# Hybrid layer step: attention, gated convolution, memory and paged-cache decode

A Trainium2 kernel in Tile, and a series of changes to it. Each change is traced through the code, then its result is given.

The kernel cuts its weight matrices into `pieces`; a standard piece is loaded by SP, split by S and V into a high and a low half in `std_conv`, and multiplied by T in `std_mm` as three products into banks of the 4-buffer `acc` pool. The activations `xhl` are made once by `x_make`, which transposes the loaded input through `ps` banks and splits it in the same way. Smaller work, such as the attention heads, the paged decode, the convolution and the final normalisation, runs as generators on the two chains of `side`, a few steps between matmul groups. SBUF tiles share slots by tag (`slot` 17, `kt` 3, `raw` 3, `whl` 3), so when all slots of a tag are held, a new tile waits until an older tile of its tag has had its last read. The main loop evacuates the previous piece, converts up to two pieces ahead, loads beyond that, and then issues the piece's matmuls.

## The inputs

The reference program's inputs, by name, type and shape:

~~~text
x_prompt: float32 [1, 512, 2048]
x_sample: float32 [8, 4, 2048]
mem_prompt: float32 [1, 256, 2048]
cache_k: float32 [1, 80, 128, 4, 128]
cache_v: float32 [1, 80, 128, 4, 128]
cache_logf: float32 [1, 80, 128, 4]
cache_mem_k: float32 [1, 8, 256, 4, 128]
cache_mem_v: float32 [1, 8, 256, 4, 128]
state_conv: float32 [1, 8, 30, 512]
page_table: int32 [8, 8]
w_in: float32 [1, 2048, 14340]
w_mem_k: float32 [1, 2048, 512]
w_mem_v: float32 [1, 2048, 512]
ln_v_g: float32 [1, 512]
ln_v_b: float32 [1, 512]
w_s: float32 [1, 4, 128, 128]
b_s: float32 [1, 4, 128]
w_dw: float32 [1, 31, 512]
b_dw: float32 [1, 512]
ln_c_g: float32 [1, 512]
ln_c_b: float32 [1, 512]
w_pw: float32 [1, 512, 512]
b_pw: float32 [1, 512]
b_f: float32 [1, 4]
w_branch: float32 [1, 4, 512, 2048]
w_out: float32 [1, 2048, 2048]
ln_g: float32 [1, 2048]
ln_b: float32 [1, 2048]
~~~

## The kernel

This version passes the check below. Parts that the changes do not touch are left out, as marked.

~~~python
from contextlib import ExitStack
import concourse.bass as bass
import concourse.tile as tile
from concourse import mybir
from concourse._compat import with_exitstack
F32 = mybir.dt.float32
F32R = mybir.dt.float32r
I32 = mybir.dt.int32
AF = mybir.ActivationFunctionType
ALU = mybir.AluOpType
AX = mybir.AxisListType
D = 2048
BW = 512
KT = D // 128
HALF = 272
NB = 8
NPG = 8
EPS = 1e-5
ALPHA = 2.0 ** 0.25
QS = 128.0 ** -0.5
NEG = -1e30
U_A, V_A, G_A, A_B, B_B, G_B, Q_C, K_C, V_C, F_C = [i * BW for i in range(10)]
G_C = F_C + 4
Q_M = G_C + BW
G_M = Q_M + BW
GATE = G_M + BW
class Side:
    def __init__(self):
        self.q = ([], [])
        self.post = []
    def add(self, gen, chain):
        self.q[chain].append(gen)
        return gen
    def later(self, f):
        self.post.append(f)
    def flush(self):
        while self.post:
            self.post.pop(0)()
    def _run(self, c):
        try:
            return next(self.q[c][0])
        except StopIteration:
            self.q[c].pop(0)
    def step(self, n):
        n = list(n)
        for i in range(max(n)):
            for c in range(2):
                if i < n[c] and self.q[c] and self._run(c):
                    n[c] = 0
    def finish(self, *gens):
        for g in gens:
            for c in range(2):
                while g in self.q[c]:
                    self._run(c)
                    self.flush()
class Piece:
    def __init__(self, **kw):
        self.steps = (2, 1)
        self.after = None
        self.evac = None
        self.__dict__.update(kw)
@with_exitstack
def hybrid_step(ctx: ExitStack, tc: tile.TileContext, I, O):
    nc = tc.nc
    V, S, G, T, SP = nc.vector, nc.scalar, nc.gpsimd, nc.tensor, nc.sync
    const = ctx.enter_context(tc.tile_pool(name="const", bufs=1))
    big = ctx.enter_context(tc.tile_pool(name="big", bufs=1))
    acc_p = ctx.enter_context(tc.tile_pool(name="acc", bufs=4, space=bass.MemoryType.PSUM))
    ps_p = ctx.enter_context(tc.tile_pool(name="ps", bufs=4, space=bass.MemoryType.PSUM))
    cnt = [0]
    def nm(p):
        cnt[0] += 1
        return f"{p}{cnt[0]}"
    def slot(shape, dt=F32, n="slot"):
        return big.tile(shape, dt, tag="slot", bufs=17, name=nm(n))
    def kt_t(shape, dt=F32, n="kt"):
        return big.tile(shape, dt, tag="kt", bufs=3, name=nm(n))
    def s2(shape, dt=F32, n="s2"):
        return big.tile(shape, dt, tag="s2", bufs=4, name=nm(n))
    def st(shape, dt=F32, n="st"):
        return big.tile(shape, dt, tag="st", bufs=8, name=nm(n))
    def ps():
        return ps_p.tile([128, 512], F32, tag="ps", name=nm("ps"))
    def accb():
        return acc_p.tile([128, 512], F32, tag="acc", name=nm("acc"))
    def ct(shape, dt=F32, n="c"):
        return const.tile(shape, dt, name=nm(n))
    w_in = I["w_in"][0]
    w_branch = I["w_branch"][0]
    w_out = I["w_out"][0]
    xp = I["x_prompt"][0]
    xs = I["x_sample"].rearrange("b t c -> (b t) c")
    memp = I["mem_prompt"][0]
    ck = I["cache_k"][0].rearrange("n p h d -> (n p) (h d)")
# ... lines 95 to 97 left out
    cmv = I["cache_mem_v"][0]
    side = Side()
    ident = ct([128, 128], n="ident")
    caus = ct([128, 128], n="caus")
    blku = ct([32, 32], n="blku")
    expd = ct([32, 128], n="expd")
    mnew = ct([128, 32], n="mnew")
    mhead = ct([128, 4], n="mhead")
    vsC = ct([64, 512], n="vsC")[32:64]
    ncr = ct([128, 256], F32R, n="ncr")
    nsel = ct([128, 2, 4], F32R, n="nsel")
    idx = big.tile([128, 64], I32, tag="ph", bufs=1, name="idx")
    stats = ct([128, 40], n="stats")
    bf8 = ct([8, 1], n="bf8")
    eps = ct([128, 1], n="eps")
    lf = ct([128, 5, 4], n="lf")
    cq = ct([128, 4, 4], n="cq")
    def tri(out, n, sign, op, fill):
        G.affine_select(out=out, in_=out, pattern=[[sign, n]], base=0, channel_multiplier=-sign,
                        compare_op=op, fill=fill)
    def consts_first():
        G.memset(ident, 0.0)
        G.affine_select(out=ident, in_=ident, pattern=[[-1, 128]], base=0, channel_multiplier=1,
                        compare_op=ALU.not_equal, fill=1.0)
    def consts_rest():
        pf = st([128, 1], n="pf")
        G.iota(pf, pattern=[[0, 1]], base=0, channel_multiplier=1, allow_small_or_imprecise_dtypes=True)
        G.dma_start(out=idx, in_=I["page_table"].rearrange("b g -> (b g)").partition_broadcast(128))
        V.tensor_scalar(out=idx, in0=idx, scalar1=128.0, scalar2=pf, op0=ALU.mult, op1=ALU.add)
        G.memset(eps, EPS)
        V.memset(bf8, 0.0)
        G.dma_start(out=bf8[0:4], in_=I["b_f"].rearrange("o h -> h o"))
        G.memset(caus, 0.0)
        tri(caus, 128, -1, ALU.is_ge, NEG)
        G.memset(blku, 1.0)
        tri(blku, 32, 1, ALU.is_ge, 0.0)
        G.affine_select(out=blku, in_=blku, pattern=[[-4, 8], [0, 4]], base=0, channel_multiplier=1,
                        compare_op=ALU.is_ge, fill=0.0)
        V.tensor_copy(out=expd.rearrange("p (h y) -> p h y", h=4), in_=blku.unsqueeze(1).to_broadcast([32, 4, 32]))
        V.tensor_reduce(out=mhead, in_=ident.rearrange("p (h y) -> p h y", h=4), axis=AX.X, op=ALU.add)
        V.memset(ncr.bitcast(F32), 0.0)
        V.memset(nsel.bitcast(F32), 0.0)
        for r in range(0, 128, 32):
            V.tensor_copy(out=nsel[r:r + 32, r // 64], in_=ident[r:r + 32, r:r + 4])
    def t_mnew():
        for _ in range(6):
            yield
        b = ps()
        T.transpose(b[:, 0:32], expd, ident[0:32, 0:32])
        V.tensor_scalar(out=mnew, in0=b[:, 0:32], scalar1=-1.0, scalar2=-NEG, op0=ALU.add, op1=ALU.mult)
        yield
    def t_cconv():
        w = s2([124, 128], n="wdwr")
        G.dma_start(out=w, in_=I["w_dw"][0].rearrange("j (c p) -> (j c) p", p=128))
        c = s2([16, 128], n="cstr")
        for i, k in enumerate(("b_dw", "ln_c_g", "ln_c_b", "b_pw")):
            G.dma_start(out=c[4 * i:4 * i + 4], in_=I[k].rearrange("o (c p) -> (o c) p", p=128))
        for _ in range(4):
            yield
        b = ps()
        T.transpose(b[:, 0:124], w, ident[0:124, 0:124])
        T.transpose(b[:, 128:144], c, ident[0:16, 0:16])
        t = big.tile([128, 140], F32, tag="ph", bufs=1, name="wdwc")
        V.tensor_copy(out=t[:, 0:124], in_=b[:, 0:124])
        V.tensor_copy(out=t[:, 124:140], in_=b[:, 128:144])
        B["wdw"] = t[:, 0:124].rearrange("p (j c) -> p j c", j=31)
        B["cst"] = t[:, 124:140]
        yield
    xhl = [None] * 4
    xraw = [None] * 4
    def x_load(kg):
        a = slot([128, 4, 512], n="xr")
        b = kt_t([16, 2, 512], n="xsr")
        SP.dma_start(out=a, in_=xp[:, kg * 512:(kg + 1) * 512].rearrange("(j p) c -> p j c", p=128))
        SP.dma_start(out=b, in_=xs[:, kg * 512:(kg + 1) * 512].rearrange("(j p) c -> p j c", p=16))
        xraw[kg] = (a, b)
    def split(hi, lo, src):
        S.activation(out=hi, in_=src, func=AF.Copy)
        V.tensor_tensor(out=lo, in0=src, in1=hi.bitcast(F32), op=ALU.subtract)
    def split_later(hi, lo, src):
        S.activation(out=hi, in_=src, func=AF.Copy)
        side.later(lambda: V.tensor_tensor(out=lo, in0=src, in1=hi.bitcast(F32), op=ALU.subtract))
    def x_make(kg):
        a, b = xraw[kg]
        h = slot([128, 4, 2, HALF], F32R, n="xh")
        l = slot([128, 4, 2, HALF], F32R, n="xl")
        for k in range(4):
            for hf in range(2):
                p = ps()
                for j in range(2):
                    T.transpose(p[:, j * 128:(j + 1) * 128], a[:, 2 * hf + j, k * 128:(k + 1) * 128], ident)
                T.transpose(p[:, 256:272], b[:, hf, k * 128:(k + 1) * 128], ident[0:16, 0:16])
                split(h[:, k, hf, :], l[:, k, hf, :], p[:, 0:HALF])
        xhl[kg] = (h, l)
    pieces = []
    def std_load(p):
        p.raw = big.tile([128, 4, 256], F32, tag="raw", bufs=3, name=nm("raw"))
        SP.dma_start(out=p.raw, in_=p.src.rearrange("(k p) c -> p k c", p=128))
    def std_conv(p):
        p.w = big.tile([128, 2, 4, 256], F32R, tag="whl", bufs=3, name=nm("whl"))
        split_later(p.w[:, 0], p.w[:, 1], p.raw)
    def std_mm(p):
        mv = p.mov()
        for c in range(2):
            side.step(p.steps)
            if p.first:
                p.st[c] = [accb() for _ in p.parts]
            for k in range(4):
                for wp, mp in ((0, 0), (0, 1), (1, 0)):
                    for i, (lo, hi) in enumerate(p.parts):
                        T.matmul(out=p.st[c][i][:, 0:hi - lo], lhsT=p.w[:, wp, k, c * 128:(c + 1) * 128],
                                 rhs=mv[mp][:, k, lo:hi],
                                 start=p.first and k == 0 and wp == 0 and mp == 0,
                                 stop=p.last and k == 3 and wp == 1)
            side.flush()
        if p.last:
            p.later = evac_col(p, 0)
    def evac_col(p, c):
        return [p.fn(c, i, p.st[c][i][:, 0:hi - lo]) for i, (lo, hi) in enumerate(p.parts)]
    def std_evac(p):
        for f in p.later + evac_col(p, 1):
            if f:
                f()
    def add_pair(src, movs, fn, done=None, parts=((0, HALF), (HALF, 2 * HALF)), steps=(2, 1), after=None):
        s = {}
        n = len(movs)
        for g in range(n):
            p = Piece(src=src[g * 512:(g + 1) * 512], mov=movs[g], first=g == 0, last=g == n - 1, st=s, fn=fn,
                      load=std_load, conv=std_conv, mm=std_mm, parts=parts, steps=steps)
            if after:
                p.after = after[g]
            if p.last:
                def ev(p=p):
                    std_evac(p)
                    if done:
                        done()
                p.evac = ev
            pieces.append(p)
    def flat(hl):
        return [t.rearrange("p k x y -> p k (x y)") for t in hl]
    xmov = [lambda kg=kg: flat(xhl[kg]) for kg in range(4)]
    def add_proj(col, fn, done=None, **kw):
        for m in range(2):
            add_pair(w_in[:, col + m * 256:col + (m + 1) * 256], xmov,
                     lambda c, hf, a, m=m: fn(2 * m + c, hf, a), done if m == 1 else None, **kw)
    def tcols(j):
        return j // 2, (j % 2) * 128
    B = {}
    def blk(n):
        B[n] = slot([128, 4, 2, HALF], n=n)
        return B[n]
    def lazy(n):
        return B[n] if n in B else blk(n)
    tasks = {}
    def ev_qc(c, hf, a):
        S.activation(out=lazy("qc")[:, c, hf, :], in_=a, func=AF.Copy, scale=QS)
    def ev_kc(c, hf, a):
        V.tensor_copy(out=lazy("kc")[:, c, hf, :], in_=a)
    def ev_vc(c, hf, a):
        S.activation(out=lazy("vcT")[:, c, hf, :], in_=a, func=AF.Copy)
    def tok_major(src, j, bank):
        n = 32 if j == 4 else 128
        if j == 4:
            sm = s2([128, 4, 32], n="sm")
            G.tensor_copy(out=sm.rearrange("p c (x y) -> p c x y", x=2), in_=src[:, :, :, 256:272])
        for c in range(4):
            if j == 4:
                i = sm[:, c, :]
            else:
                hf, o = tcols(j)
                i = src[:, c, hf, o:o + 128]
            T.transpose(bank[0:n, c * 128:(c + 1) * 128], i, ident)
    def t_kout():
        for j in range(5):
            n = 32 if j == 4 else 128
            b = ps()
            tok_major(B["kc"], j, b)
            s = s2([128, 512], n="ko")
            S.activation(out=s[0:n], in_=b[0:n], func=AF.Copy)
            SP.dma_start(out=O["ks"] if j == 4 else O["kp"][j * 128:(j + 1) * 128], in_=s[0:n])
            yield
    def t_vtok():
        B["vt"] = slot([128, 4, 512], n="vt")
        for j in range(5):
            n = 32 if j == 4 else 128
            b = ps()
            tok_major(B["vcT"], j, b)
            d = vsC if j == 4 else B["vt"][:, j, :]
            V.tensor_copy(out=d, in_=b[0:n])
            SP.dma_start(out=O["vs"] if j == 4 else O["vp"][j * 128:(j + 1) * 128], in_=d)
            yield
    def f_load(p):
        p.raw = big.tile([128, 16, 4], F32, tag="raw", bufs=3, name=nm("raw"))
        SP.dma_start(out=p.raw, in_=w_in[:, F_C:F_C + 4].rearrange("(k p) c -> p k c", p=128))
    def f_conv(p):
        p.w = big.tile([128, 16, 8], F32R, tag="whl", bufs=3, name=nm("whl"))
        split(p.w[:, :, 0:4], p.w[:, :, 4:8], p.raw)
    def f_mm(p):
        p.acc = [accb(), accb()]
        for kt in range(KT):
            for mp in range(2):
                for hf in range(2):
                    T.matmul(out=p.acc[hf][0:8, 0:HALF], lhsT=p.w[:, kt, :],
                             rhs=xhl[kt // 4][mp][:, kt % 4, hf, :], start=kt == 0 and mp == 0,
                             stop=kt == KT - 1 and mp == 1)
        side.flush()
    def f_evac(p):
        zf = kt_t([8, 2, HALF], n="zf")
        for hf in range(2):
            V.tensor_scalar(out=zf[:, hf, :], in0=p.acc[hf][0:8, 0:HALF], scalar1=bf8, scalar2=None, op0=ALU.add)
        tasks["f"] = side.add(t_f(zf), 1)
    def t_f(zf):
        zs = s2([8, 2, 16], n="zs")
# ... lines 311 to 313 left out
        for j in range(4):
            hf, o = tcols(j)
            T.transpose(b[:, j * 8:j * 8 + 8], zf[:, hf, o:o + 128], ident[0:8, 0:8])
        T.transpose(b[0:32, 32:40], zs.rearrange("p x y -> p (x y)"), ident[0:8, 0:8])
        z, a, e, u, l, m = [st([128, 5, 4], n="f" + k) for k in "zaeulm"]
        V.memset(z, 0.0)
        for q, r in ((128, slice(0, 4)), (32, slice(4, 5))):
# ... lines 321 to 323 left out
        yield
        V.tensor_scalar(out=a, in0=z, scalar1=-1.0, scalar2=None, op0=ALU.mult)
        V.tensor_tensor(out=a, in0=a, in1=z, op=ALU.max)
        S.activation(out=e, in_=a, func=AF.Exp, scale=-1.0)
        V.tensor_scalar(out=u, in0=e, scalar1=1.0, scalar2=None, op0=ALU.add)
        S.activation(out=l, in_=u, func=AF.Ln)
        yield
# ... lines 331 to 370 left out
    def softmax(P, groups=1):
        nmx = st([128, 2], n="nmx")
        rs = st([128, 2], n="rs")
        V.tensor_reduce(out=nmx[:, 0:groups], in_=P, axis=AX.X, op=ALU.max, negate=True)
        for g in range(groups):
            S.activation(out=P[:, g], in_=P[:, g], func=AF.Exp, bias=nmx[:, g:g + 1], accum_out=rs[:, g:g + 1])
        def scale():
            V.reciprocal(out=rs[:, 0:groups], in_=rs[:, 0:groups])
            for g in range(groups):
                V.tensor_scalar(out=P[:, g], in0=P[:, g], scalar1=rs[:, g:g + 1], scalar2=None, op0=ALU.mult)
        return scale
    def t_attn_c():
# ... lines 383 to 385 left out
        def st_s(h, qt):
# ... lines 387 to 397 left out
            P = s2([128, 512], n="P")
# ... lines 399 to 404 left out
        def st_t(h, qt):
            n = (qt + 1) * 128
            P = Ps.pop((h, qt))[0]
            b = ps()
            for i in range(qt + 1):
                T.transpose(b[:, i * 128:(i + 1) * 128], P[:, i * 128:(i + 1) * 128], ident)
            PT = s2([128, 512], n="PT")
            S.activation(out=PT[:, 0:n], in_=b[:, 0:n], func=AF.Copy)
            PTs[h, qt] = PT
        def st_v(h, qt):
            hf, o = tcols(qt)
            PT = PTs.pop((h, qt))
            b = ps()
            for i in range(qt + 1):
                T.matmul(out=b[:, 0:128], lhsT=vt[:, i, h * 128:(h + 1) * 128], rhs=PT[:, i * 128:(i + 1) * 128],
                         start=i == 0, stop=i == qt)
            V.tensor_copy(out=q[:, h, hf, o:o + 128], in_=b[:, 0:128])
# ... lines 422 to 434 left out
    PGS = ((7, 6, 5, 4, 3, 2, 1, 0), (7, 6, 5, 4))
    def t_decode(q, npg, load_k, load_v, fox):
# ... lines 437 to 441 left out
        L = kt_t([128, tot], n="L")
# ... lines 443 to 452 left out
        def qk(kt, kc, b):
            if b == 0:
                bank[0] = ps()
            for h in range(4):
                T.matmul(out=bank[0][32 * h:32 * h + 32, 0:nk], lhsT=Qz[:, b * 128 + h * 32:b * 128 + h * 32 + 32],
                         rhs=kt[:, h, :], start=b == 0, stop=b == 7)
            if b == 7:
                V.tensor_copy(out=L[:, kc * nk:(kc + 1) * nk], in_=bank[0][:, 0:nk])
# ... lines 461 to 550 left out
        PT = slot([128, npg, 8, 32], n="PTs")
# ... lines 552 to 573 left out
        def final(g, Oa):
            b = ps()
            for h in range(4):
                T.matmul(out=b[:, h * 16:(h + 1) * 16], lhsT=Oa[:, h * 128:(h + 1) * 128],
                         rhs=ident.rearrange("p (b z) -> p b z", b=4)[:, :, 4 * h:4 * h + 4], start=True, stop=not fox)
                if fox:
                    T.matmul(out=b[:, h * 16:(h + 1) * 16], lhsT=vsC[:, h * 128:(h + 1) * 128],
                             rhs=PnT[:, h * 32 + 16 * g:h * 32 + 16 * g + 16], start=False, stop=True)
            V.tensor_copy(out=q[:, :, g, 256:272], in_=b[:, 0:64].rearrange("p (h x) -> p h x", h=4))
# ... lines 583 to 601 left out
        yield
    def gpage(dst, src, b, pg):
        j = b * NPG + pg
        G.indirect_dma_start(out=dst, out_offset=None, in_=src,
                             in_offset=bass.IndirectOffsetOnAxis(ap=idx[:, j:j + 1], axis=0))
    def gather_k(kc, b):
        t = slot([128, 4, 512], n="kr")
        for pg in range(4):
            gpage(t[:, pg], ck, b, kc * 4 + pg)
        return t
    def gather_v(g, pg):
        t = slot([128, 4, 512], n="vr")
        for j in range(4):
            gpage(t[:, j], cv, 4 * g + j, pg)
        return t
    def mload_k(kc, b):
        t = slot([128, 2, 512], n="mkr")
        SP.dma_start(out=t, in_=cmk[b].rearrange("(g p) h d -> p g (h d)", p=128))
        return t
    def mload_v(g, pg):
        t = slot([128, 4, 512], n="mvr")
        SP.dma_start(out=t, in_=cmv[4 * g:4 * g + 4, pg * 128:(pg + 1) * 128].rearrange("b p h d -> p b (h d)"))
        return t
    def ev_qm(c, hf, a):
        S.activation(out=lazy("qm")[:, c, hf, :], in_=a, func=AF.Copy, scale=QS)
    mem = {}
    def m_load(p):
        p.raw = big.tile([128, 2, 512], F32, tag="raw", bufs=3, name=nm("raw"))
        SP.dma_start(out=p.raw, in_=p.src.rearrange("(k p) c -> p k c", p=128))
        if p.wi == 0:
            if p.kp == 0:
                mem["ring"] = slot([128, 4, 2, 256], n="mr")
            t = mem["ring"][:, p.kp % 4]
            SP.dma_start(out=t, in_=memp[:, p.kp * 256:(p.kp + 1) * 256].rearrange("(j p) c -> p j c", p=128))
            mem["r", p.kp] = t
    def m_conv(p):
        p.w = big.tile([128, 2, 2, 512], F32R, tag="whl", bufs=3, name=nm("whl"))
# ... lines 639 to 684 left out
    def t_attn_m():
# ... lines 686 to 688 left out
        def st_s(h, hf):
            b = ps()
            for j in range(2):
                T.matmul(out=b[:, j * 256:(j + 1) * 256], lhsT=q[:, h, hf, j * 128:(j + 1) * 128],
                         rhs=mkv[:, h * 256:(h + 1) * 256], start=True, stop=True)
            P = s2([128, 512], n="P")
            V.tensor_copy(out=P, in_=b)
            Ps[h, hf] = (P, softmax(P.rearrange("p (g n) -> p g n", g=2), 2))
        def st_t(h, hf):
            P = Ps.pop((h, hf))[0]
            b = ps()
            for m in range(2):
                for j in range(2):
                    T.transpose(b[:, (2 * m + j) * 128:(2 * m + j + 1) * 128],
                                P[:, j * 256 + m * 128:j * 256 + (m + 1) * 128], ident)
            PT = s2([128, 512], n="PT")
            S.activation(out=PT, in_=b, func=AF.Copy)
            PTs[h, hf] = PT
        def st_v(h, hf):
            PT = PTs.pop((h, hf))
            b = ps()
            for m in range(2):
                T.matmul(out=b[:, 0:256], lhsT=mkv[:, 1024 + m * 512 + h * 128:1024 + m * 512 + (h + 1) * 128],
                         rhs=PT[:, m * 256:(m + 1) * 256], start=m == 0, stop=m == 1)
            V.tensor_copy(out=q[:, h, hf, 0:256], in_=b[:, 0:256])
# ... lines 714 to 726 left out
    def ev_gate(n, br, wait=()):
        tmp = {}
        def fn(c, hf, a):
            if br not in B:
                side.finish(*[tasks[t] for t in wait])
                B[br] = (slot([128, 4, 2, HALF], F32R, n="bh"), slot([128, 4, 2, HALF], F32R, n="bl"))
            if c % 2 == 0 and hf == 0:
# ... lines 734 to 737 left out
            def rest():
                V.tensor_tensor(out=sg, in0=sg, in1=B[n][:, c, hf, :], op=ALU.mult)
                split(B[br][0][:, c, hf, :], B[br][1][:, c, hf, :], sg)
            return rest
        return fn
    hacc = [None] * 4
    def add_gates(i, br, first, afters=None):
        for m in range(8):
            sgs = {}
            def ev_sig(c, hf, a, sgs=sgs):
                if not sgs:
                    sgs[0] = kt_t([128, 2, 2, HALF], n="gs")
                S.activation(out=sgs[0][:, c, hf, :], in_=a, func=AF.Sigmoid)
            def ev_prod(c, hf, a, sgs=sgs, m=m):
                mt = 2 * m + c
                if hacc[mt // 4] is None:
                    hacc[mt // 4] = slot([128, 4, 2, HALF], n="h")
                hd = hacc[mt // 4][:, mt % 4, hf, :]
                s = sgs[0][:, c, hf, :]
                if first:
                    V.tensor_tensor(out=hd, in0=a, in1=s, op=ALU.mult)
                else:
                    V.tensor_tensor(out=s, in0=a, in1=s, op=ALU.mult)
                    G.tensor_tensor(out=hd, in0=hd, in1=s, op=ALU.add)
# ... lines 762 to 764 left out
    def ev_va(c, hf, a):
        S.activation(out=lazy("va")[:, c, hf, :], in_=a, func=AF.Gelu_apprx_tanh)
    def ev_ua(c, hf, a):
        S.activation(out=lazy("ua")[:, c, hf, :], in_=a, func=AF.Gelu_apprx_tanh)
# ... lines 769 to 846 left out
    def ev_ab(c, hf, a):
        S.activation(out=lazy("ab")[:, c, hf, :], in_=a, func=AF.Copy)
# ... lines 849 to 861 left out
    def t_b():
# ... lines 863 to 876 left out
        for c in range(4):
            T.transpose(b[0:30, c * 128:(c + 1) * 128], hb[:, c, 512:542], ident)
        o = s2([30, 512], n="cvo")
        S.activation(out=o, in_=b[0:30], func=AF.Copy)
        SP.dma_start(out=O["cvp"], in_=o)
        yield
        for g in range(2):
            b = ps()
            hc = s2([128, 4, 120], n="hc")
            for c in range(4):
                G.tensor_copy(out=hc[:, c].rearrange("p (b i) -> p b i", b=4), in_=hs[:, c, 4 * g:4 * g + 4, 4:34])
                T.transpose(b[0:120, c * 128:(c + 1) * 128], hc[:, c], ident)
            o = s2([120, 512], n="cvo")
            S.activation(out=o, in_=b[0:120], func=AF.Copy)
            SP.dma_start(out=O["cvs"].rearrange("b i c -> (b i) c")[g * 120:(g + 1) * 120], in_=o)
            yield
        y = blk("yb")
        ys = s2([128, 4, 8, 4], n="ys")
        for t in range(4):
            tmp = kt_t([128, 4, 8, 31], n="cvt")
            G.tensor_tensor(out=tmp, in0=hs[:, :, :, t:t + 31],
                            in1=wdw.rearrange("p j c -> p c j").unsqueeze(2).to_broadcast([128, 4, 8, 31]), op=ALU.mult)
            V.tensor_reduce(out=ys[:, :, :, t], in_=tmp, axis=AX.X, op=ALU.add)
            yield
        for c in range(4):
            V.tensor_scalar(out=y[:, c, :, 256:272], in0=ys[:, c].rearrange("p (x b) t -> p x (b t)", x=2),
                            scalar1=cst[:, c:c + 1], scalar2=None, op0=ALU.add)
        yield
        for c in range(4):
            yv = y[:, c, :, 0:256]
            for j in range(31):
                hv = hb[:, c, j:j + 512].rearrange("p (x t) -> p x t", x=2)
                if j == 0:
                    V.tensor_scalar(out=yv, in0=hv, scalar1=wdw[:, 0, c:c + 1], scalar2=cst[:, c:c + 1], op0=ALU.mult,
                                    op1=ALU.add)
                else:
                    V.scalar_tensor_tensor(out=yv, in0=hv, scalar=wdw[:, j, c:c + 1], in1=yv, op0=ALU.mult,
                                           op1=ALU.add)
# ... lines 915 to 920 left out
        for hf in range(2):
            yv = y[:, :, hf, :]
            b = ps()
            for c in range(4):
                T.matmul(out=b[:, 0:HALF], lhsT=jn, rhs=y[:, c, hf, :], start=c == 0, stop=c == 3)
            V.tensor_tensor(out=yv, in0=yv, in1=b[:, 0:HALF].unsqueeze(1).to_broadcast([128, 4, HALF]),
                            op=ALU.subtract)
            sq = kt_t([128, 4, HALF], n="sq")
            S.activation(out=sq, in_=yv, func=AF.Square)
            yield
            b = ps()
            for c in range(4):
                T.matmul(out=b[:, 0:HALF], lhsT=jn, rhs=sq[:, c, :], start=c == 0, stop=c == 3)
            r = s2([128, HALF], n="rs")
            S.activation(out=r, in_=b[:, 0:HALF], func=AF.Sqrt, bias=eps)
            V.reciprocal(out=r, in_=r)
            rs.append(r)
            yield
        B["yhl"] = (slot([128, 4, 2, HALF], F32R, n="yh"), slot([128, 4, 2, HALF], F32R, n="yl"))
        for hf in range(2):
            yv = y[:, :, hf, :]
            G.tensor_tensor(out=yv, in0=yv, in1=rs[hf].unsqueeze(1).to_broadcast([128, 4, HALF]), op=ALU.mult)
            for c in range(4):
                z = y[:, c, hf, :]
                s = s2([128, HALF], n="ysg")
                S.activation(out=s, in_=z, func=AF.Sigmoid, scale=cst[:, 4 + c:5 + c], bias=cst[:, 8 + c:9 + c])
                V.tensor_scalar(out=z, in0=z, scalar1=cst[:, 4 + c:5 + c], scalar2=cst[:, 8 + c:9 + c], op0=ALU.mult,
                                op1=ALU.add)
                G.tensor_tensor(out=z, in0=z, in1=s, op=ALU.mult)
                split(B["yhl"][0][:, c, hf, :], B["yhl"][1][:, c, hf, :], z)
                yield
    def ev_gb(c, hf, a):
        sg = s2([128, HALF], n="sg")
        S.activation(out=sg, in_=a, func=AF.Sigmoid)
        V.tensor_tensor(out=lazy("gb")[:, c, hf, :], in0=a, in1=sg, op=ALU.mult)
    def ev_pw(c, hf, a):
        if "brB" not in B:
            B["brB"] = (slot([128, 4, 2, HALF], F32R, n="bh"), slot([128, 4, 2, HALF], F32R, n="bl"))
        o = s2([128, HALF], n="pw")
        V.scalar_tensor_tensor(out=o, in0=a, scalar=B["cst"][:, 12 + c:13 + c], in1=B["gb"][:, c, hf, :], op0=ALU.add,
                               op1=ALU.mult)
        split(B["brB"][0][:, c, hf, :], B["brB"][1][:, c, hf, :], o)
    hhl = [None] * 4
    OPARTS = ((0, 288), (288, 544))
    def h_split(i):
        def go():
            hhl[i] = (slot([128, 4, 544], F32R, n="hh"), slot([128, 4, 544], F32R, n="hl"))
            for lo, n, hf, o in ((0, HALF, 0, 0), (HALF, 16, 1, 256), (288, 256, 1, 0)):
                split(hhl[i][0][:, :, lo:lo + n], hhl[i][1][:, :, lo:lo + n], hacc[i][:, :, hf, o:o + n])
        return go
    hmov = [lambda i=i: hhl[i] for i in range(4)]
    fin = {}
    def fin_load(g):
        fin["x", g] = [slot([128, D], n="xa") for _ in range(3 - g)]
        for j in range(2):
            SP.dma_start(out=fin["x", g][j], in_=xp[(2 * g + j) * 128:(2 * g + j + 1) * 128])
        if g == 0:
            SP.dma_start(out=fin["x", g][2][0:32], in_=xs)
            fin["g"] = slot([128, D], n="lng")
            fin["b"] = slot([128, D], n="lnb")
            SP.dma_start(out=fin["g"], in_=I["ln_g"][0].partition_broadcast(128))
            SP.dma_start(out=fin["b"], in_=I["ln_b"][0].partition_broadcast(128))
            fin["st"] = slot([128, 3, 8, 6], n="fst")
    def ev_out(g):
        def fn(c, _, a):
            if c == 0:
                fin["y"] = kt_t([128, 2, 288], n="yT")
            S.activation(out=fin["y"][:, c, 0:a.shape[1]], in_=a, func=AF.Copy)
        return fn
    def done_out(g, m):
        def go():
            fin["t", g, m] = side.add(t_out(g, m, fin["y"]), 0)
        return go
    def t_out(g, m, y):
        for j in range(3 - g):
            n = 32 if j == 2 else 128
            b = ps()
            for c in range(2):
                T.transpose(b[0:n, c * 128:(c + 1) * 128], y[:, c, j * 128:j * 128 + n], ident)
            x = fin["x", g][j][0:n, m * 256:(m + 1) * 256]
            V.scalar_tensor_tensor(out=x, in0=x, scalar=ALPHA, in1=b[0:n, 0:256], op0=ALU.mult, op1=ALU.add)
            V.bn_stats(out=fin["st"][0:n, j, m], in_=x)
            yield
        if m == 7:
            fin["t", g] = side.add(t_ln(g), 1)
    def t_ln(g):
        js = (2, 0, 1) if g == 0 else (0, 1)
        par = {}
        for j in js:
            n = 32 if j == 2 else 128
            mv = st([128, 2], n="lmv")
            r = st([128, 2], n="lr")
            V.bn_aggr(out=mv[0:n], in_=fin["st"][0:n, j])
            S.activation(out=r[0:n, 0:1], in_=mv[0:n, 1:2], func=AF.Sqrt, bias=eps[0:n])
            par[j] = (n, mv, r)
        yield
        for j in js:
            n, mv, r = par[j]
            V.reciprocal(out=r[0:n, 0:1], in_=r[0:n, 0:1])
            V.scalar_tensor_tensor(out=r[0:n, 1:2], in0=mv[0:n, 0:1], scalar=-1.0, in1=r[0:n, 0:1], op0=ALU.mult,
                                   op1=ALU.mult)
        yield
        for j in js:
            n, mv, r = par[j]
            x = fin["x", g][j]
            for q in (3, 0, 1, 2):
                w = slice(q * 512, (q + 1) * 512)
                xq, lg, lb = x[0:n, w], fin["g"][0:n, w], fin["b"][0:n, w]
                if q == 3 and j < 2:
                    S.activation(out=xq, in_=xq, func=AF.Identity, scale=r[0:n, 0:1], bias=r[0:n, 1:2])
                    G.tensor_tensor(out=xq, in0=xq, in1=lg, op=ALU.mult)
                    G.tensor_tensor(out=xq, in0=xq, in1=lb, op=ALU.add)
                else:
                    V.scalar_tensor_tensor(out=xq, in0=xq, scalar=mv[0:n, 0:1], in1=lg, op0=ALU.subtract, op1=ALU.mult)
                    V.scalar_tensor_tensor(out=xq, in0=xq, scalar=r[0:n, 0:1], in1=lb, op0=ALU.mult, op1=ALU.add)
                yield
            if j == 2:
                SP.dma_start(out=O["ys"], in_=x[0:n])
            else:
                for w in (slice(0, 1024), slice(1024, 2048)):
                    SP.dma_start(out=O["yp"][(2 * g + j) * 128:(2 * g + j + 1) * 128, w], in_=x[:, w])
            yield
    def qc_done():
        tasks["dk"] = side.add(t_decode(B["qc"], NPG, gather_k, gather_v, True), 0)
    def kc_done():
        tasks["ko"] = side.add(t_kout(), 1)
    def vc_done():
        tasks["vt"] = side.add(t_vtok(), 1)
        tasks["ac"] = side.add(t_attn_c(), 1)
    def qm_done():
        tasks["dm"] = side.add(t_decode(B["qm"], 2, mload_k, mload_v, False), 0)
    add_proj(Q_C, ev_qc, qc_done)
    fp = Piece(load=f_load, conv=f_conv, mm=f_mm)
    fp.evac = lambda: f_evac(fp)
    pieces.append(fp)
    add_proj(K_C, ev_kc, kc_done)
    add_proj(V_C, ev_vc, vc_done)
    add_proj(Q_M, ev_qm)
    for kp in range(8):
        for wi, w in enumerate(("w_mem_k", "w_mem_v")):
            p = Piece(load=m_load, conv=m_conv, mm=m_mm, wi=wi, kp=kp, src=I[w][0][kp * 256:(kp + 1) * 256])
            if kp == 7:
                p.evac = lambda p=p: m_evac(p)
            pieces.append(p)
    marks = {"qm": len(pieces) - 16}
    add_proj(V_A, ev_va, lambda: tasks.__setitem__("a", side.add(t_a(), 1)))
    add_proj(U_A, ev_ua, lambda: B.__setitem__("ua_done", 1))
    add_proj(G_C, ev_gate("qc", "brC", ("dk", "ac")))
    add_gates(2, "brC", True)
    add_proj(G_M, ev_gate("qm", "brM", ("dm", "am")))
    add_gates(3, "brM", False)
    marks["conv"] = len(pieces)
    add_proj(A_B, ev_ab)
    add_proj(B_B, ev_bb, lambda: tasks.__setitem__("b", side.add(t_b(), 1)))
    add_proj(G_A, ev_gate("ua", "brA", ("a",)))
    add_gates(0, "brA", False)
    add_proj(G_B, ev_gb)
    marks["pw"] = len(pieces)
    for m in range(2):
        add_pair(I["w_pw"][0][:, m * 256:(m + 1) * 256], [lambda: flat(B["yhl"])],
                 lambda c, hf, a, m=m: ev_pw(2 * m + c, hf, a))
    add_gates(1, "brB", False, [h_split(0), h_split(1), h_split(2), None])
    marks["out"] = len(pieces)
    for g in range(2):
        for m in range(8):
            add_pair(w_out[:, m * 256:(m + 1) * 256], hmov, ev_out(g), done_out(g, m), parts=OPARTS[g:g + 1], steps=(1, 1))
    at = {
        marks["qm"]: qm_done,
        marks["conv"]: lambda: side.add(t_cconv(), 1),
        marks["pw"]: lambda: side.finish(tasks["b"]),
        marks["out"]: h_split(3),
        marks["out"] + 1: lambda: fin_load(0),
        marks["out"] + 28: lambda: fin_load(1),
    }
    with tc.manual_schedule():
        consts_first()
        x_load(0)
        pieces[0].load(pieces[0])
        x_load(1)
        pieces[1].load(pieces[1])
        x_load(2)
        pieces[2].load(pieces[2])
        x_make(0)
        pieces[0].conv(pieces[0])
        side.flush()
        x_load(3)
        consts_rest()
        tasks["mn"] = side.add(t_mnew(), 1)
        n = len(pieces)
        nload = 3
        nconv = 1
        for i, p in enumerate(pieces):
            if i and pieces[i - 1].evac:
                pieces[i - 1].evac()
            if i in at:
                at[i]()
            while nconv <= min(i + 2, n - 1):
                pieces[nconv].conv(pieces[nconv])
                nconv += 1
                while nload < min(nconv + 2, n):
                    pieces[nload].load(pieces[nload])
                    nload += 1
            if i < 4 and i:
                x_make(i)
            p.mm(p)
            if p.after:
                p.after()
        pieces[-1].evac()
        side.finish(*side.q[0])
        side.finish(*[g for q in side.q for g in list(q)])
_INS = ["x_prompt", "x_sample", "mem_prompt", "cache_k", "cache_v", "cache_logf", "cache_mem_k", "cache_mem_v",
        "state_conv", "page_table", "w_in", "w_mem_k", "w_mem_v", "ln_v_g", "ln_v_b", "w_s", "b_s", "w_dw", "b_dw",
        "ln_c_g", "ln_c_b", "w_pw", "b_pw", "b_f", "w_branch", "w_out", "ln_g", "ln_b"]
_OUTS = [(1, 512, 2048), (8, 4, 2048),
         (1, 1, 512, 4, 128), (1, 1, 512, 4, 128), (1, 1, 512, 4), (1, 1, 30, 512),
         (1, 1, 256, 4, 128), (1, 1, 256, 4, 128),
         (1, 8, 4, 4, 128), (1, 8, 4, 4, 128), (1, 8, 4, 4), (1, 8, 30, 512), (1, 8, 4, 512)]
def kernel(**inputs):
    import numpy as _np
    import concourse.bacc as _bacc
    import concourse.tile as _tile
    from concourse import mybir as _mybir
    from concourse.bass_utils import run_bass_kernel_spmd as _run
    nc = _bacc.Bacc("TRN2", target_bir_lowering=False, num_devices=1)
    arrays, ins, outs = {}, {}, []
    for name in _INS:
        a = _np.ascontiguousarray(inputs[name])
        arrays[f"in_{name}_dram"] = a
        ins[name] = nc.dram_tensor(f"in_{name}_dram", a.shape, _mybir.dt.from_np(a.dtype), kind="ExternalInput").ap()
    for i, shape in enumerate(_OUTS):
        outs.append(nc.dram_tensor(f"out_{i}_dram", shape, _mybir.dt.float32, kind="ExternalOutput").ap())
# ... lines 1152 to 1168 left out
    r = _run(nc, [arrays], core_ids=[0])
    return tuple(r.results[0][f"out_{i}_dram"] for i in range(len(_OUTS)))
~~~

## The check

Each version is built for the chip and then run in the instruction-level simulator with its race detector on. The run must end, and the outputs must be finite and agree with the reference within bounds. A version can fail by a data race (a PSUM bank conflict among them), a semaphore race, a deadlock, NaN or inf, wrong values, a read of memory that it has not written, or a refusal by the build. The simulator fills memory that was never written with NaN and refuses most reads of bytes that still belong to an earlier tile. Tile gives a tile its slot at its first write; tiles of one tag take their slots in the order in which the code first writes them, while other ready work may be reordered; a deadlock over slots is found when the kernel is built.

## Change 1, to the kernel above

~~~diff
--- before.py
+++ after.py
@@ -123,7 +123,6 @@
         pf = st([128, 1], n="pf")
         G.iota(pf, pattern=[[0, 1]], base=0, channel_multiplier=1, allow_small_or_imprecise_dtypes=True)
         G.dma_start(out=idx, in_=I["page_table"].rearrange("b g -> (b g)").partition_broadcast(128))
-        V.tensor_scalar(out=idx, in0=idx, scalar1=128.0, scalar2=pf, op0=ALU.mult, op1=ALU.add)
         G.memset(eps, EPS)
         V.memset(bf8, 0.0)
         G.dma_start(out=bf8[0:4], in_=I["b_f"].rearrange("o h -> h o"))
@@ -136,6 +135,7 @@
         V.tensor_copy(out=expd.rearrange("p (h y) -> p h y", h=4), in_=blku.unsqueeze(1).to_broadcast([32, 4, 32]))
         V.tensor_reduce(out=mhead, in_=ident.rearrange("p (h y) -> p h y", h=4), axis=AX.X, op=ALU.add)
         V.memset(ncr.bitcast(F32), 0.0)
+        V.tensor_scalar(out=idx, in0=idx, scalar1=128.0, scalar2=pf, op0=ALU.mult, op1=ALU.add)
         V.memset(nsel.bitcast(F32), 0.0)
         for r in range(0, 128, 32):
             V.tensor_copy(out=nsel[r:r + 32, r // 64], in_=ident[r:r + 32, r:r + 4])
@@ -168,8 +168,11 @@
     def x_load(kg):
         a = slot([128, 4, 512], n="xr")
         b = kt_t([16, 2, 512], n="xsr")
-        SP.dma_start(out=a, in_=xp[:, kg * 512:(kg + 1) * 512].rearrange("(j p) c -> p j c", p=128))
-        SP.dma_start(out=b, in_=xs[:, kg * 512:(kg + 1) * 512].rearrange("(j p) c -> p j c", p=16))
+        S.dma_start(out=b, in_=xs[:, kg * 512:(kg + 1) * 512].rearrange("(j p) c -> p j c", p=16))
+        w = 512 if kg else 128
+        for o in range(0, 512, w):
+            SP.dma_start(out=a[:, :, o:o + w],
+                         in_=xp[:, kg * 512 + o:kg * 512 + o + w].rearrange("(j p) c -> p j c", p=128))
         xraw[kg] = (a, b)
     def split(hi, lo, src):
         S.activation(out=hi, in_=src, func=AF.Copy)
@@ -177,18 +180,17 @@
     def split_later(hi, lo, src):
         S.activation(out=hi, in_=src, func=AF.Copy)
         side.later(lambda: V.tensor_tensor(out=lo, in0=src, in1=hi.bitcast(F32), op=ALU.subtract))
-    def x_make(kg):
+    def x_make(kg, k):
         a, b = xraw[kg]
-        h = slot([128, 4, 2, HALF], F32R, n="xh")
-        l = slot([128, 4, 2, HALF], F32R, n="xl")
-        for k in range(4):
-            for hf in range(2):
-                p = ps()
-                for j in range(2):
-                    T.transpose(p[:, j * 128:(j + 1) * 128], a[:, 2 * hf + j, k * 128:(k + 1) * 128], ident)
-                T.transpose(p[:, 256:272], b[:, hf, k * 128:(k + 1) * 128], ident[0:16, 0:16])
-                split(h[:, k, hf, :], l[:, k, hf, :], p[:, 0:HALF])
-        xhl[kg] = (h, l)
+        if k == 0:
+            xhl[kg] = (slot([128, 4, 2, HALF], F32R, n="xh"), slot([128, 4, 2, HALF], F32R, n="xl"))
+        h, l = xhl[kg]
+        for hf in range(2):
+            p = ps()
+            for j in range(2):
+                T.transpose(p[:, j * 128:(j + 1) * 128], a[:, 2 * hf + j, k * 128:(k + 1) * 128], ident)
+            T.transpose(p[:, 256:272], b[:, hf, k * 128:(k + 1) * 128], ident[0:16, 0:16])
+            split(h[:, k, hf, :], l[:, k, hf, :], p[:, 0:HALF])
     pieces = []
     def std_load(p):
         p.raw = big.tile([128, 4, 256], F32, tag="raw", bufs=3, name=nm("raw"))
@@ -196,19 +198,20 @@
     def std_conv(p):
         p.w = big.tile([128, 2, 4, 256], F32R, tag="whl", bufs=3, name=nm("whl"))
         split_later(p.w[:, 0], p.w[:, 1], p.raw)
+    def mm_k(p, mv, c, k):
+        if p.first and k == 0:
+            p.st[c] = [accb() for _ in p.parts]
+        for wp, mp in ((0, 0), (0, 1), (1, 0)):
+            for i, (lo, hi) in enumerate(p.parts):
+                T.matmul(out=p.st[c][i][:, 0:hi - lo], lhsT=p.w[:, wp, k, c * 128:(c + 1) * 128],
+                         rhs=mv[mp][:, k, lo:hi], start=p.first and k == 0 and wp == 0 and mp == 0,
+                         stop=p.last and k == 3 and wp == 1)
     def std_mm(p):
         mv = p.mov()
         for c in range(2):
             side.step(p.steps)
-            if p.first:
-                p.st[c] = [accb() for _ in p.parts]
             for k in range(4):
-                for wp, mp in ((0, 0), (0, 1), (1, 0)):
-                    for i, (lo, hi) in enumerate(p.parts):
-                        T.matmul(out=p.st[c][i][:, 0:hi - lo], lhsT=p.w[:, wp, k, c * 128:(c + 1) * 128],
-                                 rhs=mv[mp][:, k, lo:hi],
-                                 start=p.first and k == 0 and wp == 0 and mp == 0,
-                                 stop=p.last and k == 3 and wp == 1)
+                mm_k(p, mv, c, k)
             side.flush()
         if p.last:
             p.later = evac_col(p, 0)
@@ -992,6 +995,7 @@
             fin["t", g, m] = side.add(t_out(g, m, fin["y"]), 0)
         return go
     def t_out(g, m, y):
+        yield 1
         for j in range(3 - g):
             n = 32 if j == 2 else 128
             b = ps()
@@ -1093,35 +1097,47 @@
         marks["out"] + 28: lambda: fin_load(1),
     }
     with tc.manual_schedule():
+        n = len(pieces)
+        nload, nconv = 0, 0
+        def load():
+            nonlocal nload
+            pieces[nload].load(pieces[nload])
+            nload += 1
+        def conv():
+            nonlocal nconv
+            pieces[nconv].conv(pieces[nconv])
+            nconv += 1
+            while nload < min(nconv + 2, n):
+                load()
         consts_first()
-        x_load(0)
-        pieces[0].load(pieces[0])
-        x_load(1)
-        pieces[1].load(pieces[1])
-        x_load(2)
-        pieces[2].load(pieces[2])
-        x_make(0)
-        pieces[0].conv(pieces[0])
+        for kg in range(3):
+            x_load(kg)
+            load()
+        seq = [(i, k) for i in range(4) for k in range(4)]
+        x_make(0, 0)
+        conv()
         side.flush()
         x_load(3)
-        consts_rest()
+        for j, (i, k) in enumerate(seq):
+            if j + 1 < len(seq):
+                x_make(*seq[j + 1])
+            if k == 1:
+                conv()
+            for c in range(2):
+                mm_k(pieces[i], pieces[i].mov(), c, k)
+            side.flush()
+            if j == 2:
+                consts_rest()
+        pieces[3].later = evac_col(pieces[3], 0)
         tasks["mn"] = side.add(t_mnew(), 1)
-        n = len(pieces)
-        nload = 3
-        nconv = 1
-        for i, p in enumerate(pieces):
+        for i in range(4, n):
+            p = pieces[i]
             if i and pieces[i - 1].evac:
                 pieces[i - 1].evac()
             if i in at:
                 at[i]()
             while nconv <= min(i + 2, n - 1):
-                pieces[nconv].conv(pieces[nconv])
-                nconv += 1
-                while nload < min(nconv + 2, n):
-                    pieces[nload].load(pieces[nload])
-                    nload += 1
-            if i < 4 and i:
-                x_make(i)
+                conv()
             p.mm(p)
             if p.after:
                 p.after()
~~~

The change interleaves `x_make`, split by `k`, with the first four pieces' matmuls through `mm_k`, issues the `xsr` loads from `S`, moves `consts_rest` and the `idx` arithmetic later, and adds a `yield 1` to `t_out`. Two things are to be checked: whether each accumulator is started once before `evac_col` reads it, and whether `x_load(3)` can get its `kt` slot given what `S` issues afterwards.

`add_pair` gives pieces 0 to 3 one shared `st`, with `first` on piece 0 and `last` on piece 3. `mm_k` fills `p.st[c]` at step 0 only: 2 columns by 2 parts, the 4 banks of `acc`. `start` falls there once per bank, and `pieces[3].later = evac_col(pieces[3], 0)` follows step 15. Each accumulator is started once and read after its last matmul.

`kt` has `bufs=3`, all held by the `xsr` tiles of groups 0, 1 and 2. `x_load(3)` comes after `x_make(0, 0)` alone, so its `S.dma_start(out=b, ...)` waits for group 0's tile, which `x_make(0, 3)` must still read at step 2.

On T those transposes stand behind step 1's `mm_k`, which reads `h[:, 1]`. The `S.activation` that writes `h[:, 1]` in `x_make(0, 1)` is issued on S after the DMA. The Trainium skill's page "DMA: Bandwidth & Descriptors" places a DMA's wait on the issuing sequencer, so S stops there. The `ps` slots close the circle too: `x_make(0, 3)` opens the seventh tile on 4 slots, and tiles three to six must first be read by activations that stand behind the DMA on S. Nothing in this circle can move: a deadlock.

Verdict: it deadlocks.

Result: the version deadlocked.

~~~text
DeadlockException: Deadlock detected!
Tile xsr30_127 (needed by I-128, InstDMACopy from kernel.py::171) is waiting for a slot of tag 'kt' of pool 'big' (bufs=3); all of that tag's slots are held by xsr16_89, xsr19_98, xsr22_104.
Tile raw53_297 (needed by I-298, InstDMACopy from kernel.py::197) is waiting for a slot of tag 'raw' of pool 'big' (bufs=3); all of that tag's slots are held by raw20_101, raw23_107, raw40_172.
If the tiles on a line above must be live at the same time, raise bufs= for their tag or give some of them another tag.
  line 1183, in kernel: with _tile.TileContext(nc) as tc:
~~~

## Change 2, to the kernel above

This one passes the check and is taken as given; a later change starts from it.

~~~diff
--- before.py
+++ after.py
@@ -196,19 +196,20 @@
     def std_conv(p):
         p.w = big.tile([128, 2, 4, 256], F32R, tag="whl", bufs=3, name=nm("whl"))
         split_later(p.w[:, 0], p.w[:, 1], p.raw)
+    def mm_k(p, mv, c, k):
+        if p.first and k == 0:
+            p.st[c] = [accb() for _ in p.parts]
+        for wp, mp in ((0, 0), (0, 1), (1, 0)):
+            for i, (lo, hi) in enumerate(p.parts):
+                T.matmul(out=p.st[c][i][:, 0:hi - lo], lhsT=p.w[:, wp, k, c * 128:(c + 1) * 128],
+                         rhs=mv[mp][:, k, lo:hi], start=p.first and k == 0 and wp == 0 and mp == 0,
+                         stop=p.last and k == 3 and wp == 1)
     def std_mm(p):
         mv = p.mov()
         for c in range(2):
             side.step(p.steps)
-            if p.first:
-                p.st[c] = [accb() for _ in p.parts]
             for k in range(4):
-                for wp, mp in ((0, 0), (0, 1), (1, 0)):
-                    for i, (lo, hi) in enumerate(p.parts):
-                        T.matmul(out=p.st[c][i][:, 0:hi - lo], lhsT=p.w[:, wp, k, c * 128:(c + 1) * 128],
-                                 rhs=mv[mp][:, k, lo:hi],
-                                 start=p.first and k == 0 and wp == 0 and mp == 0,
-                                 stop=p.last and k == 3 and wp == 1)
+                mm_k(p, mv, c, k)
             side.flush()
         if p.last:
             p.later = evac_col(p, 0)
~~~

## Change 3, on top of change 2

~~~diff
--- before.py
+++ after.py
@@ -123,7 +123,6 @@
         pf = st([128, 1], n="pf")
         G.iota(pf, pattern=[[0, 1]], base=0, channel_multiplier=1, allow_small_or_imprecise_dtypes=True)
         G.dma_start(out=idx, in_=I["page_table"].rearrange("b g -> (b g)").partition_broadcast(128))
-        V.tensor_scalar(out=idx, in0=idx, scalar1=128.0, scalar2=pf, op0=ALU.mult, op1=ALU.add)
         G.memset(eps, EPS)
         V.memset(bf8, 0.0)
         G.dma_start(out=bf8[0:4], in_=I["b_f"].rearrange("o h -> h o"))
@@ -136,6 +135,7 @@
         V.tensor_copy(out=expd.rearrange("p (h y) -> p h y", h=4), in_=blku.unsqueeze(1).to_broadcast([32, 4, 32]))
         V.tensor_reduce(out=mhead, in_=ident.rearrange("p (h y) -> p h y", h=4), axis=AX.X, op=ALU.add)
         V.memset(ncr.bitcast(F32), 0.0)
+        V.tensor_scalar(out=idx, in0=idx, scalar1=128.0, scalar2=pf, op0=ALU.mult, op1=ALU.add)
         V.memset(nsel.bitcast(F32), 0.0)
         for r in range(0, 128, 32):
             V.tensor_copy(out=nsel[r:r + 32, r // 64], in_=ident[r:r + 32, r:r + 4])
@@ -164,31 +164,34 @@
         B["cst"] = t[:, 124:140]
         yield
     xhl = [None] * 4
-    xraw = [None] * 4
+    xraw, xsraw = [None] * 4, [None] * 4
     def x_load(kg):
         a = slot([128, 4, 512], n="xr")
-        b = kt_t([16, 2, 512], n="xsr")
-        SP.dma_start(out=a, in_=xp[:, kg * 512:(kg + 1) * 512].rearrange("(j p) c -> p j c", p=128))
-        SP.dma_start(out=b, in_=xs[:, kg * 512:(kg + 1) * 512].rearrange("(j p) c -> p j c", p=16))
-        xraw[kg] = (a, b)
+        w = 512 if kg else 128
+        for o in range(0, 512, w):
+            SP.dma_start(out=a[:, :, o:o + w],
+                         in_=xp[:, kg * 512 + o:kg * 512 + o + w].rearrange("(j p) c -> p j c", p=128))
+        xraw[kg] = a
+    def xs_load(kg):
+        xsraw[kg] = kt_t([16, 2, 512], n="xsr")
+        SP.dma_start(out=xsraw[kg], in_=xs[:, kg * 512:(kg + 1) * 512].rearrange("(j p) c -> p j c", p=16))
     def split(hi, lo, src):
         S.activation(out=hi, in_=src, func=AF.Copy)
         V.tensor_tensor(out=lo, in0=src, in1=hi.bitcast(F32), op=ALU.subtract)
     def split_later(hi, lo, src):
         S.activation(out=hi, in_=src, func=AF.Copy)
         side.later(lambda: V.tensor_tensor(out=lo, in0=src, in1=hi.bitcast(F32), op=ALU.subtract))
-    def x_make(kg):
-        a, b = xraw[kg]
-        h = slot([128, 4, 2, HALF], F32R, n="xh")
-        l = slot([128, 4, 2, HALF], F32R, n="xl")
-        for k in range(4):
-            for hf in range(2):
-                p = ps()
-                for j in range(2):
-                    T.transpose(p[:, j * 128:(j + 1) * 128], a[:, 2 * hf + j, k * 128:(k + 1) * 128], ident)
-                T.transpose(p[:, 256:272], b[:, hf, k * 128:(k + 1) * 128], ident[0:16, 0:16])
-                split(h[:, k, hf, :], l[:, k, hf, :], p[:, 0:HALF])
-        xhl[kg] = (h, l)
+    def x_make(kg, k):
+        a, b = xraw[kg], xsraw[kg]
+        if k == 0:
+            xhl[kg] = (slot([128, 4, 2, HALF], F32R, n="xh"), slot([128, 4, 2, HALF], F32R, n="xl"))
+        h, l = xhl[kg]
+        for hf in range(2):
+            p = ps()
+            for j in range(2):
+                T.transpose(p[:, j * 128:(j + 1) * 128], a[:, 2 * hf + j, k * 128:(k + 1) * 128], ident)
+            T.transpose(p[:, 256:272], b[:, hf, k * 128:(k + 1) * 128], ident[0:16, 0:16])
+            split(h[:, k, hf, :], l[:, k, hf, :], p[:, 0:HALF])
     pieces = []
     def std_load(p):
         p.raw = big.tile([128, 4, 256], F32, tag="raw", bufs=3, name=nm("raw"))
@@ -993,6 +996,7 @@
             fin["t", g, m] = side.add(t_out(g, m, fin["y"]), 0)
         return go
     def t_out(g, m, y):
+        yield 1
         for j in range(3 - g):
             n = 32 if j == 2 else 128
             b = ps()
@@ -1094,23 +1098,44 @@
         marks["out"] + 28: lambda: fin_load(1),
     }
     with tc.manual_schedule():
+        n = len(pieces)
+        nload, nconv = 0, 0
+        def load():
+            nonlocal nload
+            pieces[nload].load(pieces[nload])
+            nload += 1
+        def conv():
+            nonlocal nconv
+            pieces[nconv].conv(pieces[nconv])
+            nconv += 1
+            while nload < min(nconv + 2, n):
+                load()
         consts_first()
-        x_load(0)
-        pieces[0].load(pieces[0])
-        x_load(1)
-        pieces[1].load(pieces[1])
-        x_load(2)
-        pieces[2].load(pieces[2])
-        x_make(0)
-        pieces[0].conv(pieces[0])
+        for kg in range(3):
+            xs_load(kg)
+            x_load(kg)
+            load()
+        seq = [(i, k) for i in range(4) for k in range(4)]
+        x_make(0, 0)
+        conv()
         side.flush()
         x_load(3)
-        consts_rest()
+        for j, (i, k) in enumerate(seq):
+            if j + 1 < len(seq):
+                x_make(*seq[j + 1])
+            if k == 1:
+                conv()
+            for c in range(2):
+                mm_k(pieces[i], pieces[i].mov(), c, k)
+            side.flush()
+            if j == 2:
+                consts_rest()
+            if j == 3:
+                xs_load(3)
+        pieces[3].later = evac_col(pieces[3], 0)
         tasks["mn"] = side.add(t_mnew(), 1)
-        n = len(pieces)
-        nload = 3
-        nconv = 1
-        for i, p in enumerate(pieces):
+        for i in range(4, n):
+            p = pieces[i]
             if i and pieces[i - 1].evac:
                 pieces[i - 1].evac()
             if i in at:
~~~

The change interleaves `x_make`, split by `k`, with the first four pieces' matmuls, separates `xs_load` from `x_load`, issues `xs_load(3)` after step `j == 3`, moves `consts_rest` and the `idx` arithmetic later, and adds `yield 1` to `t_out`. Two things are to be checked: whether the last reads of the first `xsr` tile precede `xs_load(3)`, and whether each piece's `p.w` is complete before `mm_k` reads it.

`x_make(*seq[j + 1])` runs one step ahead, so `x_make(0, 3)`, the last reader of group 0's `xsr`, is issued at `j == 2`. `xs_load(3)` is issued at `j == 3`, as the fourth `kt` tile on 3 slots. Its DMA waits on SP, and group 0's transposes, splits and matmuls need only DMAs that SP issued earlier. The slot comes free, and the new tile's first reader is `x_make(3, 0)` at `j == 11`.

Piece 0 is converted by `conv()` and `side.flush()` before the loop. Piece `i + 1` is converted at `k == 1`, step 4i + 1; the flush that ends this step issues the subtraction for the low half, and the piece's first `mm_k` is at step 4i + 4, or for piece 4 in the main loop. On 3 `whl` slots piece 3 takes piece 0's slot at step 9, after piece 0's last matmul at step 3. Both halves are written before they are read.

`consts_rest` still issues the DMA into `idx` before the `V.tensor_scalar` on it, and `gpage` runs only after `qc_done`. `t_mnew`, now added before piece 4, writes `mnew` at its seventh resume, in piece 7, before `qc_done` adds `t_decode`. The `yield 1` makes `t_out` start one `side.step` later; the writes to its `y` are issued before `done_out` adds it.

Verdict: it passes the check.

Result: the version passed the check.

## Change 4, on top of change 3

~~~diff
--- before.py
+++ after.py
@@ -996,7 +996,6 @@
             fin["t", g, m] = side.add(t_out(g, m, fin["y"]), 0)
         return go
     def t_out(g, m, y):
-        yield 1
         for j in range(3 - g):
             n = 32 if j == 2 else 128
             b = ps()
@@ -1141,13 +1140,7 @@
             if i in at:
                 at[i]()
             while nconv <= min(i + 2, n - 1):
-                pieces[nconv].conv(pieces[nconv])
-                nconv += 1
-                while nload < min(nconv + 2, n):
-                    pieces[nload].load(pieces[nload])
-                    nload += 1
-            if i < 4 and i:
-                x_make(i)
+                conv()
             p.mm(p)
             if p.after:
                 p.after()
~~~

The change removes the `yield 1` at the head of `t_out` and replaces the main loop's inline conversion and loading, with its `x_make` branch, by calls to `conv()`. Two things are to be checked: whether both columns of `fin["y"]` are written before `t_out` transposes them, and whether `conv()` advances `nconv` and `nload` so that every piece is loaded and converted once before its `mm`.

`ev_out`'s `fn` allocates `fin["y"]` at `c == 0` and writes one column on S per call. Column 0 is written when the last piece's `std_mm` calls `evac_col(p, 0)`, column 1 when `pieces[i - 1].evac()` evaluates `p.later + evac_col(p, 1)`. `done()` comes after that and only creates and queues the generator; its body starts when a later `side.step` or `side.finish` resumes it. The transposes therefore follow both writes. They read columns 0 to 287 for g = 0 and 0 to 255 for g = 1, the widths that `OPARTS` gives.

The prologue converts piece 0, then one piece at each of steps 1, 5, 9 and 13, and enters the loop with `nconv` 5 and `nload` 7. At `i` = 4 two calls of `conv()` convert pieces 5 and 6 and load 7 and 8. From `i` = 5 on, one call converts `i + 2` and loads `i + 4`, until `n` ends it. In this loop `nconv` rises by one per call and `nload` by one until it reaches `n`, so no piece is skipped or taken twice, and each is converted before its `mm`. The deleted `x_make(i)` asked for `i < 4`, while `range(4, n)` starts at 4.

Verdict: it passes the check.

Result: the version passed the check.

## Change 5, on top of change 3

~~~diff
--- before.py
+++ after.py
@@ -135,7 +135,6 @@
         V.tensor_copy(out=expd.rearrange("p (h y) -> p h y", h=4), in_=blku.unsqueeze(1).to_broadcast([32, 4, 32]))
         V.tensor_reduce(out=mhead, in_=ident.rearrange("p (h y) -> p h y", h=4), axis=AX.X, op=ALU.add)
         V.memset(ncr.bitcast(F32), 0.0)
-        V.tensor_scalar(out=idx, in0=idx, scalar1=128.0, scalar2=pf, op0=ALU.mult, op1=ALU.add)
         V.memset(nsel.bitcast(F32), 0.0)
         for r in range(0, 128, 32):
             V.tensor_copy(out=nsel[r:r + 32, r // 64], in_=ident[r:r + 32, r:r + 4])
@@ -167,11 +166,16 @@
     xraw, xsraw = [None] * 4, [None] * 4
     def x_load(kg):
         a = slot([128, 4, 512], n="xr")
-        w = 512 if kg else 128
-        for o in range(0, 512, w):
-            SP.dma_start(out=a[:, :, o:o + w],
-                         in_=xp[:, kg * 512 + o:kg * 512 + o + w].rearrange("(j p) c -> p j c", p=128))
         xraw[kg] = a
+        if kg:
+            SP.dma_start(out=a, in_=xp[:, kg * 512:(kg + 1) * 512].rearrange("(j p) c -> p j c", p=128))
+            return
+        p = pieces[0]
+        p.raw = big.tile([128, 4, 256], F32, tag="raw", bufs=3, name=nm("raw"))
+        for k in range(4):
+            SP.dma_start(out=a[:, :, k * 128:(k + 1) * 128],
+                         in_=xp[:, k * 128:(k + 1) * 128].rearrange("(j p) c -> p j c", p=128))
+            SP.dma_start(out=p.raw[:, k], in_=p.src[k * 128:(k + 1) * 128])
     def xs_load(kg):
         xsraw[kg] = kt_t([16, 2, 512], n="xsr")
         SP.dma_start(out=xsraw[kg], in_=xs[:, kg * 512:(kg + 1) * 512].rearrange("(j p) c -> p j c", p=16))
@@ -1111,18 +1115,25 @@
             while nload < min(nconv + 2, n):
                 load()
         consts_first()
-        for kg in range(3):
+        xs_load(0)
+        x_load(0)
+        nload = 1
+        for kg in (1, 2):
             xs_load(kg)
             x_load(kg)
             load()
         seq = [(i, k) for i in range(4) for k in range(4)]
+        p = pieces[0]
+        p.w = big.tile([128, 2, 4, 256], F32R, tag="whl", bufs=3, name=nm("whl"))
+        nconv = 1
         x_make(0, 0)
-        conv()
-        side.flush()
+        split(p.w[:, 0, 0], p.w[:, 1, 0], p.raw[:, 0])
         x_load(3)
         for j, (i, k) in enumerate(seq):
             if j + 1 < len(seq):
                 x_make(*seq[j + 1])
+            if j < 3:
+                split(p.w[:, 0, j + 1], p.w[:, 1, j + 1], p.raw[:, j + 1])
             if k == 1:
                 conv()
             for c in range(2):
@@ -1141,13 +1152,7 @@
             if i in at:
                 at[i]()
             while nconv <= min(i + 2, n - 1):
-                pieces[nconv].conv(pieces[nconv])
-                nconv += 1
-                while nload < min(nconv + 2, n):
-                    pieces[nload].load(pieces[nload])
-                    nload += 1
-            if i < 4 and i:
-                x_make(i)
+                conv()
             p.mm(p)
             if p.after:
                 p.after()
~~~

The change loads and splits the first piece in four parts within the prologue, removes the `V.tensor_scalar` on `idx` from `consts_rest`, and calls `conv()` in the main loop. Two things are to be checked: whether the first `raw` slot's remaining reads can finish while the load from `conv()` waits for a slot, and whether `idx` holds the row numbers of `ck` and `cv` when `gpage` reads it.

At `j == 1` the load of piece 3 waits on SP for a `raw` slot; in piece 0's, `p.raw[:, 3]` is still unread. The `split` of `j == 2` reads it on S and V, from a DMA that SP issued earlier, and nothing ahead of it needs the waiting load. The slot comes free, so no circle forms.

`consts_rest` fills `idx` from `page_table` with `partition_broadcast(128)`: in each of the 64 columns all 128 partitions hold the same page number n. The rows of `ck` are laid out by `"n p h d -> (n p) (h d)"`, so token p of page n is row 128n + p. The deleted line was what multiplied by 128.0 and added `pf`; `pf` is now written and never read. `gpage` hands `idx[:, j:j + 1]` to the gather, and all 128 partitions fetch row n, one row 128 times. That row exists, so the data is finite and nothing is refused.

`qc_done` feeds these gathers to `t_decode`, whose `final` writes `q[:, :, g, 256:272]`. Those sample columns reach `O["ys"]` through the `"qc"` gate and `w_out`, with wrong values.

Verdict: it gives wrong values.

Result: the version gave wrong values.

~~~text
output 0 (1, 512, 2048): relative error 9.272e-07 (under 2e-2 is asked for); farthest at (0, 290, 1798): -6.232604026794434 for -6.232632637023926
output 1 (8, 4, 2048): relative error 7.937e-02 (under 2e-2 is asked for); farthest at (3, 0, 1891): -2.3538079261779785 for -3.5171539783477783
output 2 (1, 1, 512, 4, 128): relative error 4.425e-07 (under 2e-2 is asked for); farthest at (0, 0, 148, 2, 8): -3.3374862670898438 for -3.337489128112793
output 3 (1, 1, 512, 4, 128): relative error 4.416e-07 (under 2e-2 is asked for); farthest at (0, 0, 267, 0, 87): -0.5440635085105896 for -0.5440604090690613
output 4 (1, 1, 512, 4): relative error 2.693e-06 (under 2e-2 is asked for); farthest at (0, 0, 15, 0): -0.3897428512573242 for -0.3897458016872406
[cut]
~~~
